# A change to a kernel

A Trainium2 kernel in Tile. Each change is traced through the code before it is run; then its result is given, and at the end why.

## The inputs

From the reference program:

~~~python
D_MODEL = 2048
BATCH = 1
SEQ = 256
DEPTH = 2
N_MIXERS = 2
N_CONV_LAYERS = (DEPTH + 1) // 2
N_GLA_LAYERS = DEPTH // 2
CONV_WIDTH = 31
GLA_HEADS = 4
GLA_DK = D_MODEL // 2
GLA_DV = D_MODEL
GLA_HEAD_K = GLA_DK // GLA_HEADS
GLA_HEAD_V = GLA_DV // GLA_HEADS
GLA_GATE_RANK = 16
GLA_GATE_TAU = 16.0
GLA_CHUNK = 64
GLA_IN_WIDTH = 2 * GLA_DK + 2 * GLA_DV + GLA_GATE_RANK
D_FF = -(-8 * D_MODEL // (3 * 256)) * 256
N_MOD = 6
EPS = 1e-6
kernel_name = "hybrid_conformerconv_gla_sandwich_adaln"
_drawn_inputs = setup_inputs
def setup_inputs(seed: int = 0) -> dict:
    key = jax.random.key(seed)
    ks = iter(jax.random.split(key, 32))
    D = D_MODEL
    def nrm(shape, scale):
        return jax.random.normal(next(ks), shape, jnp.float32) * scale
    def gain(shape):
        return 1.0 + nrm(shape, 0.02)
    return {
        "x": nrm((BATCH, SEQ, D), 1.0),
        "c": nrm((BATCH, D), 1.0),
        "w_ada": nrm((DEPTH, D, N_MOD * D), D ** -0.5),
        "b_ada": nrm((DEPTH, N_MOD * D), 0.02),
        "pre_mix_g": gain((DEPTH, D)),
        "post_mix_g": gain((DEPTH, D)),
        "pre_ffn_g": gain((DEPTH, D)),
        "post_ffn_g": gain((DEPTH, D)),
        "conv_w_pw1": nrm((N_CONV_LAYERS, D, 2 * D), D ** -0.5),
        "conv_b_pw1": nrm((N_CONV_LAYERS, 2 * D), 0.02),
        "conv_w_dw": nrm((N_CONV_LAYERS, CONV_WIDTH, D), CONV_WIDTH ** -0.5),
        "conv_b_dw": nrm((N_CONV_LAYERS, D), 0.02),
        "conv_ln_g": gain((N_CONV_LAYERS, D)),
        "conv_ln_b": nrm((N_CONV_LAYERS, D), 0.02),
        "conv_w_pw2": nrm((N_CONV_LAYERS, D, D), D ** -0.5),
        "conv_b_pw2": nrm((N_CONV_LAYERS, D), 0.02),
        "gla_w_in": nrm((N_GLA_LAYERS, D, GLA_IN_WIDTH), D ** -0.5),
        "gla_w_gate_up": nrm((N_GLA_LAYERS, GLA_GATE_RANK, GLA_DK), GLA_GATE_RANK ** -0.5),
        "gla_b_gate": nrm((N_GLA_LAYERS, GLA_DK), 0.02),
        "gla_norm_g": gain((N_GLA_LAYERS, GLA_DV)),
        "gla_w_out": nrm((N_GLA_LAYERS, GLA_DV, D), GLA_DV ** -0.5),
        "ffn_w_in": nrm((DEPTH, D, 2 * D_FF), D ** -0.5),
        "ffn_w_out": nrm((DEPTH, D_FF, D), D_FF ** -0.5),
    }
def setup_inputs(seed=0):
    import zlib
    import numpy as np
    out = dict(_drawn_inputs(seed))
    spreads = {}
    factors = {'post_mix_g': 3.116,
     'post_ffn_g': 3.977,
     'conv_b_pw1': 4.207,
     'conv_ln_g': 3.003,
     'gla_b_gate': 8.0,
     'gla_norm_g': 179.471,
     'conv_ln_b': 4.084,
     'conv_b_pw2': 2.7}
    for name, (base, spread) in spreads.items():
        noise = np.random.default_rng([zlib.crc32(name.encode()), seed]).standard_normal(out[name].shape)
        drawn = base * np.exp(spread * noise) if base else spread * noise
        out[name] = __import__('jax').numpy.asarray(drawn.astype(out[name].dtype))
    for name, factor in factors.items():
        out[name] = (out[name] * factor).astype(out[name].dtype)
    return out
~~~

## The kernel

This version passes the check below. Lines that stand in the diff are not repeated here, as marked.

~~~python
from contextlib import ExitStack
import concourse.bass as bass
import concourse.tile as tile
from concourse import mybir
from concourse._compat import with_exitstack
F32 = mybir.dt.float32
F32R = mybir.dt.float32r
I8 = mybir.dt.int8
AF = mybir.ActivationFunctionType
ALU = mybir.AluOpType
PSUM = bass.MemoryType.PSUM
P = 128
D = 2048
KD = D // P
T = 256
FF = 5632
KF = FF // P
KH = KF // 2
WIDTH = 31
PAD = WIDTH - 1
HEADS = 4
DK = 1024
KK = DK // P
RANK = 16
EPS = 1e-6
# ... lines 26 to 32 stand in the diff
PW1_OBS = [ob for i in range(KD) for ob in (i, KD + i)]
AQK_OBS = [2 * KK] + [ob for h in range(HEADS) for ob in (2 * h, 2 * h + 1, KK + 2 * h, KK + 2 * h + 1)]
def ffn_in_obs(half):
# ... lines 36 to 42 stand in the diff
    "wo": block_order(list(range(KD)), KD, 0),
}
for _l in range(2):
    ORDERS[f"in{_l}0"] = block_order(ffn_in_obs(0), KD, GROUP)
    ORDERS[f"in{_l}1"] = block_order(ffn_in_obs(1), KD, 0)
    for _h in range(2):
        ORDERS[f"out{_l}{_h}"] = block_order(list(range(KD)), KH, 0)
def spread(main, extra):
    out, done = [], 0
    for i, m in enumerate(main):
        out.append(m)
        want = (i + 1) * len(extra) // len(main)
        out.extend(extra[done:want])
        done = want
    return out
def tile_order():
    def w(name):
# ... lines 60 to 67 stand in the diff
    return order
COLS = {}
_at = 0
# ... lines 71 to 77 stand in the diff
NCOLS = _at
@with_exitstack
def trunk(ctx: ExitStack, tc: tile.TileContext, a: dict, out: bass.AP):
    nc = tc.nc
    const = ctx.enter_context(tc.tile_pool(name="const", bufs=1))
    rawp = ctx.enter_context(tc.tile_pool(name="rawp", bufs=5))
    hip = ctx.enter_context(tc.tile_pool(name="hip", bufs=4))
    lop = ctx.enter_context(tc.tile_pool(name="lop", bufs=4))
    tmp = ctx.enter_context(tc.tile_pool(name="tmp", bufs=2))
    ps = ctx.enter_context(tc.tile_pool(name="ps", bufs=4, space=PSUM))
# ... lines 88 to 101 stand in the diff
        return par[:, COLS[name][0] + i : COLS[name][0] + i + n]
    ones = const.tile([P, P], F32, tag="ones", name="ones")
    nc.vector.memset(ones, 1.0)
    mean_w = const.tile([P, P], F32, tag="mean_w", name="mean_w")
    nc.vector.memset(mean_w, 1.0 / D)
    inv_d = mean_w[:, 0:1]
    inv_e = const.tile([P, 1], F32, tag="inv_e", name="inv_e")
    nc.vector.memset(inv_e, HEADS / D)
    mhalf = const.tile([P, 2], F32, tag="mhalf", name="mhalf")
    nc.vector.memset(mhalf, -0.5)
    mod = const.tile([P, 2 * 6 * KD], F32, tag="mod", name="mod")
    der = const.tile([P, 8, KD], F32, tag="der", name="der")
# ... lines 114 to 153 stand in the diff
            lo = lop.tile([P, HALF * P], F32R, tag="lo", name=f"lo{state['emitted']}")
            nc.scalar.copy(hi, part)
            eng.tensor_tensor(out=lo, in0=part, in1=hi.bitcast(F32), op=ALU.subtract)
            halves[state["emitted"]] = (hi, lo)
            state["emitted"] += 1
    def pump(upto):
        while state["emitted"] <= upto and state["next"] < len(order):
            pump_one()
    def next_half():
# ... lines 163 to 168 stand in the diff
        for idx, (ob, k) in enumerate(ORDERS[name]):
            if idx % HALF == 0:
                w_hi, w_lo = next_half()
            if ob not in live:
                live[ob] = [ps.tile([P, 512], F32, tag="mm", name=f"{name}_{ob}")[:, :T], 0]
            acc, n = live[ob]
            s = slice((idx % HALF) * P, (idx % HALF + 1) * P)
            x_hi, x_lo = act(k)
            nc.tensor.matmul(acc, w_hi[:, s], x_hi, start=n == 0, stop=False)
            nc.tensor.matmul(acc, w_hi[:, s], x_lo, start=False, stop=False)
            nc.tensor.matmul(acc, w_lo[:, s], x_hi, start=False, stop=n == kts - 1)
            live[ob][1] = n + 1
            if n == kts - 1:
                live.pop(ob)
                on_done(ob, acc)
                if step is not None:
                    step()
    def h_act(k):
        return h_hi[:, k, :], h_lo[:, k, :]
    def sum_sq(ssp, sq, w, first, last):
        for t in range(2):
            nc.tensor.matmul(
                ssp[:, t : t + 1], sq[:, t * P : (t + 1) * P], w,
                start=first and t == 0, stop=last, skip_group_check=True,
# ... lines 193 to 254 stand in the diff
            nc.vector.memset(u[:, :PAD], 0.0)
        mean = ps2.tile([P, 512], F32, tag="rb", name="mean")[:, :T]
        first = {}
        def conv_done(ob, acc):
            if ob < KD:
                first[ob] = acc
                return
            b = ob - KD
            xa = first.pop(b)
            sg = cv.tile([P, T], F32, tag="sg", name=f"sg{b}", bufs=2)
            nc.scalar.activation(out=sg, in_=acc, func=AF.Sigmoid, bias=col("conv_b_pw1", ob))
            u = up[b % 3]
            nc.vector.scalar_tensor_tensor(
                out=u[:, PAD:], in0=xa, scalar=col("conv_b_pw1", b), in1=sg, op0=ALU.add, op1=ALU.mult
# ... lines 269 to 275 stand in the diff
                        out=o, in0=u[:, w : w + T], scalar1=cw, scalar2=col("conv_b_dw", b), op0=ALU.mult, op1=ALU.add
                    )
                elif w == 1:
                    nc.vector.tensor_scalar(out=o, in0=u[:, w : w + T], scalar1=cw, scalar2=None, op0=ALU.mult)
                else:
# ... lines 281 to 287 stand in the diff
        product("pw1", KD, h_act, conv_done)
        ssl = new_ss("ssl")
        for k in range(KD):
            nc.vector.tensor_tensor(out=uc[:, k, :], in0=uc[:, k, :], in1=mean, op=ALU.subtract)
            sq = new_sq(f"l_sq{k}")
            nc.scalar.square(sq, uc[:, k, :])
# ... lines 294 to 330 stand in the diff
                    i = ob - KF
                    g = gates.pop(i)
# ... lines 333 to 357 stand in the diff
        nc.vector.memset(sc0, 0.0)
        nc.vector.memset(sc1, 0.0)
        vt = y.rearrange("p (t k) n -> p t (k n)", t=2)
        with tc.tile_pool(name="scores", bufs=1) as sp:
            wgu = sp.tile([RANK, DK], F32, tag="wgu", name="wgu")
            nc.sync.dma_start(out=wgu, in_=a["wgu"])
            at = sp.tile([P, T], F32, tag="at", name="at")
            bc = sp.tile([P, KK, T], F32, tag="bc", name="bc")
            gm = y[:, :KK, :]
            keep = sp.tile([P, T], F32, tag="keep", name="keep")
            nc.vector.memset(keep, 1.0)
            work = []
            def gates():
                nc.scalar.preload_act_table_set("natural_log_exp_and_others")
                for j in range(KK):
                    z = ps2.tile([P, 512], F32, tag="acc", name=f"z{j}", bufs=2)[:, :T]
                    nc.tensor.matmul(z, wgu[:, j * P : (j + 1) * P], at[:RANK, :], start=True, stop=True)
                    bg = col("gla_b_gate", j)
                    nc.scalar.activation(out=bc[:, j, :], in_=z, func=AF.Abs, bias=bg)
                    nc.vector.tensor_scalar(
                        out=gm[:, j, :], in0=z, scalar1=bg, scalar2=0.0, op0=ALU.add, op1=ALU.min
                    )
                nc.scalar.activation(out=bc, in_=bc, func=AF.Exp, scale=-1.0)
                nc.scalar.activation(out=bc, in_=bc, func=AF.Ln, bias=1.0)
                nc.vector.tensor_tensor(out=gm, in0=gm, in1=bc, op=ALU.subtract)
                for j in range(KK):
                    nc.vector.tensor_tensor_scan(
                        out=bc[:, j, :], data0=keep, data1=gm[:, j, :], initial=0.0, op0=ALU.mult, op1=ALU.add
                    )
            qk = {}
            def level(h, s):
                q, k = qk[h]
                n = 2 * T // (2 * s)
                src = bc[:, 2 * h : 2 * h + 2, :].rearrange("p k (m s) -> p (k m) s", s=2 * s)
                e = sp.tile([P, 2, T], F32, tag="e", name=f"e{h}_{s}", bufs=3)
                ev = e.rearrange("p k (m s) -> p (k m) s", s=2 * s)
                nc.vector.tensor_tensor(
                    out=ev, in0=src, in1=src[:, :, s - 1 : s].to_broadcast([P, n, 2 * s]), op=ALU.subtract
                )
                for w, sgn, m in ((slice(0, s), -1.0, k), (slice(s, 2 * s), 1.0, q)):
                    nc.scalar.activation(out=ev[:, :, w], in_=ev[:, :, w], func=AF.Exp, scale=sgn / 16.0)
                    mv = m.rearrange("p k (m s) -> p (k m) s", s=2 * s)
                    nc.vector.tensor_tensor(out=ev[:, :, w], in0=ev[:, :, w], in1=mv[:, :, w], op=ALU.mult)
                sps = ps2.tile([P, 512], F32, tag="acc", name=f"s{h}_{s}", bufs=2)
                if s == P:
                    for j in range(2):
                        nc.tensor.matmul(sps[:, :P], e[:, j, :P], e[:, j, P:], start=j == 0, stop=j == 1)
                    nc.scalar.copy(sc0[:, h, P:], sps[:, :P])
                    return
                merge(h, sps, e, e, {64: 0, 32: 1, 16: 2, 8: 3, 4: 4, 2: 5, 1: 6}[s])
            def merge(h, sps, lhs, rhs, m):
                for t in range(2):
                    c = slice(t * P, (t + 1) * P)
                    for j in range(2):
                        nc.tensor.matmul(sps[:, c], lhs[:, j, c], rhs[:, j, c], start=j == 0, stop=j == 1)
                nc.vector.copy_predicated(sc0[:, h, :P], masks[:, m, :], sps[:, :P])
                nc.vector.copy_predicated(sc1[:, h, :], masks[:, m, :], sps[:, P:T])
            def diagonal(h):
                q, k = qk[h]
                sps = ps2.tile([P, 512], F32, tag="acc", name=f"s{h}_0", bufs=2)
                merge(h, sps, k, q, 7)
            def aqk_done(ob, acc):
                if ob == 2 * KK:
                    nc.scalar.copy(at[:RANK, :], acc[:RANK, :])
                    gates()
                    return
                h = (ob % KK) // 2
                if h not in qk:
                    qk[h] = [
                        sp.tile([P, 2, T], F32, tag=tag, name=f"{tag}{h}", bufs=HEADS) for tag in ("q", "k")
                    ]
                which = ob // KK
                nc.scalar.activation(
                    out=qk[h][which][:, ob % 2, :], in_=acc, func=AF.Copy, scale=1.0 if which else 0.0625
                )
                if which and ob % 2:
                    work.extend((h, s) for s in (128, 64, 32, 16, 8, 4, 2, 1, 0))
            def step(n=1):
                for _ in range(n):
                    if work:
                        h, s = work.pop(0)
                        if s:
                            level(h, s)
                        else:
                            diagonal(h)
            product("aqk", KD, h_act, aqk_done, step)
            accs = {}
            for idx, (ob, k) in enumerate(ORDERS["v"]):
                if idx % HALF == 0:
                    w_hi, w_lo = next_half()
                if ob % 4:
                    continue
                g = ob // 4
                if k == 0:
                    accs = [ps.tile([P, 512], F32, tag="mm", name=f"v{g}_{t}") for t in range(2)]
                s = slice((idx % HALF) * P, (idx % HALF + 4) * P)
                for t in range(2):
                    c = slice(t * P, (t + 1) * P)
                    nc.tensor.matmul(accs[t], h_hi[:, k, c], w_hi[:, s], start=k == 0, stop=False)
                    nc.tensor.matmul(accs[t], h_hi[:, k, c], w_lo[:, s], start=False, stop=False)
                    nc.tensor.matmul(accs[t], h_lo[:, k, c], w_hi[:, s], start=False, stop=k == KD - 1)
                if k == KD - 1:
                    for t in range(2):
                        nc.scalar.copy(vt[:, t, g * 512 : (g + 1) * 512], accs[t])
                if k % 2:
                    step()
            step(len(work))
        with tc.tile_pool(name="og", bufs=1) as op:
            o_hi = op.tile([P, KD, T], F32R, tag="o_hi", name="o_hi")
            o_lo = op.tile([P, KD, T], F32R, tag="o_lo", name="o_lo")
# ... lines 468 to 474 stand in the diff
                    nc.tensor.matmul(po, vt[:, 0, e], sc0[:, h, :], start=True, stop=False)
# ... lines 476 to 510 stand in the diff
    from concourse.bass_utils import run_bass_kernel_spmd
    f = {k: np.asarray(v) for k, v in inputs.items()}
    def tiles(w, name):
        seq = np.array(ORDERS[name])
        k, n = w.shape
        blocks = w.reshape(k // P, P, n // P, P)[seq[:, 1], :, seq[:, 0], :]
        t = blocks.reshape(len(seq) // TILE, TILE, P, P).transpose(0, 2, 1, 3)
        return np.ascontiguousarray(t).reshape(len(seq) // TILE, P, TILE * P)
    def columns(v):
        return v.reshape(-1, P).T
# ... lines 521 to 534 stand in the diff
        m[:, n, :] = (i > j) & ((i // (2 * s)) == (j // (2 * s))) & ((i // s) != (j // s))
    m[:, 7, :] = i == j
    arr["masks"] = m
    arr["ident"] = np.eye(P, dtype=np.float32)
    arr["pw1"] = tiles(f["conv_w_pw1"][0], "pw1")
    arr["pw2"] = tiles(f["conv_w_pw2"][0], "pw2")
    w_in = f["gla_w_in"][0]
    aqk = np.zeros((D, 2 * DK + P), w_in.dtype)
    aqk[:, : 2 * DK] = w_in[:, : 2 * DK]
    aqk[:, 2 * DK : 2 * DK + RANK] = w_in[:, 2 * DK + 2 * D :]
    arr["aqk"] = tiles(aqk, "aqk")
    arr["v"] = tiles(w_in[:, 2 * DK : 2 * DK + D], "v")
    arr["r"] = tiles(w_in[:, 2 * DK + D : 2 * DK + 2 * D], "r")
    arr["wo"] = tiles(f["gla_w_out"][0], "wo")
    arr["wgu"] = np.ascontiguousarray(f["gla_w_gate_up"][0])
    for l in range(2):
        for h in range(2):
            arr[f"in{l}{h}"] = tiles(f["ffn_w_in"][l], f"in{l}{h}")
            arr[f"out{l}{h}"] = tiles(f["ffn_w_out"][l][h * KH * P : (h + 1) * KH * P], f"out{l}{h}")
    nc = bacc.Bacc("TRN2", target_bir_lowering=False, num_devices=1)
    arrays, aps = {}, {}
    for name, v in arr.items():
        arrays[f"in_{name}_dram"] = v
        aps[name] = nc.dram_tensor(f"in_{name}_dram", v.shape, mybir.dt.from_np(v.dtype), kind="ExternalInput").ap()
    out = nc.dram_tensor("out_0_dram", (P, KD, T), F32, kind="ExternalOutput").ap()
    with tile.TileContext(nc) as tc:
        trunk(tc, aps, out)
    res = run_bass_kernel_spmd(nc, [arrays], core_ids=[0])
    got = np.asarray(res.results[0]["out_0_dram"])
    return np.ascontiguousarray(got.transpose(2, 1, 0).reshape(1, T, D))
~~~

## The check

Each version is built for the chip and then run in the instruction-level simulator with its race detector on. The run must end, and the outputs must be finite and agree with the reference within bounds. A version can fail by a data race, a semaphore race, a deadlock, NaN or inf, wrong values, a read of memory that it has not written, or a refusal by the build. The simulator fills memory that was never written with NaN and refuses most reads of bytes that still belong to an earlier tile. Tile gives a tile its slot at its first write; tiles of one tag take their slots in the order in which the code first writes them, while other ready work may be reordered; a deadlock over slots is found when the kernel is built.

## Change 1, to the kernel above

~~~diff
--- before.py
+++ after.py
@@ -26,7 +26,9 @@
 GROUP = 4
 TILE = 16
 HALF = 8
+POOL_TILES = 4
 SH1, SC1, GT1, SH2, SC2, GT2 = range(6)
+PE_CHUNKS = (GT1, SC2, SH2)
 def block_order(obs, kt, group):
     head, rest = obs[:group], obs[group:]
     return [(ob, k) for k in range(kt) for ob in head] + [(ob, k) for ob in rest for k in range(kt)]
@@ -36,7 +38,7 @@
     return [ob for i in range(half * KH, (half + 1) * KH) for ob in (i, KF + i)]
 ORDERS = {
     "pw1": block_order(PW1_OBS, KD, GROUP),
-    "pw2": block_order(list(range(KD)), KD, 0),
+    "pw2": block_order(list(range(KD)), KD, GROUP),
     "aqk": block_order(AQK_OBS, KD, GROUP),
     "v": [(4 * g + j, k) for g in range(4) for k in range(KD) for j in range(4)],
     "r": block_order(list(range(KD)), KD, 0),
@@ -60,8 +62,18 @@
         return [("w", name, i) for i in range(len(ORDERS[name]) // TILE)]
     def ada(layer, *chunks):
         return [("ada", layer, c * KD + i) for c in chunks for i in range(KD)]
-    order = ada(0, SC1, SH1) + w("pw1") + ada(0, GT1) + w("pw2") + ada(0, SC2, SH2)
-    order += spread(w("in00") + w("out00") + w("in01") + w("out01"), ada(0, GT2) + ada(1, SC1, SH1, GT1))
+    def adap(*chunks):
+        return [("adap", PE_CHUNKS.index(c), k) for c in chunks for k in range(KD)]
+    pw1, pw2 = w("pw1"), w("pw2")
+    late = adap(*PE_CHUNKS)
+    order = ada(0, SC1)
+    order[2:2] = [("par", 0, 0)]
+    order[4:4] = [("x", 0, 0)]
+    order += spread(ada(0, SH1), pw1[:GROUP])
+    order += spread(pw1[GROUP:], late[:28]) + late[28:36]
+    order += spread(pw2, late[36:])
+    ffn0 = w("in00") + w("out00") + w("in01") + w("out01")
+    order += spread(ffn0, ada(0, GT2) + ada(1, SC1, SH1, GT1) + [("masks", 0, 0)])
     order += w("aqk") + w("v")
     order += spread(w("r") + w("wo"), ada(1, SC2, SH2))
     order += spread(w("in10") + w("out10") + w("in11") + w("out11"), ada(1, GT2))
@@ -71,7 +83,7 @@
 for _name, _n in [
     ("pre_mix_g", 2 * KD), ("post_mix_g", 2 * KD), ("pre_ffn_g", 2 * KD), ("post_ffn_g", 2 * KD),
     ("conv_b_pw1", 2 * KD), ("conv_b_dw", KD), ("conv_ln_g", KD), ("conv_ln_b", KD), ("conv_b_pw2", KD),
-    ("gla_norm_g", KD), ("gla_b_gate", KK), ("b_ada", 2 * 6 * KD), ("conv_w_dw", KD * WIDTH),
+    ("gla_norm_g", KD), ("gla_b_gate", KK), ("b_ada", 2 * 6 * KD),
 ]:
     COLS[_name] = (_at, _n)
     _at += _n
@@ -88,14 +100,15 @@
     ps2 = ctx.enter_context(tc.tile_pool(name="ps2", bufs=1, space=PSUM))
     cb = const.tile([P, D], F32, tag="cb", name="cb")
     nc.sync.dma_start(out=cb, in_=a["c"].to_broadcast([P, D]))
-    x = const.tile([P, KD, T], F32, tag="x", name="x")
-    nc.sync.dma_start(out=x, in_=a["x"])
-    par = const.tile([P, NCOLS], F32, tag="par", name="par")
-    nc.sync.dma_start(out=par, in_=a["par"])
-    masks = const.tile([P, 8, P], I8, tag="masks", name="masks")
+    cc = const.tile([P, KD], F32, tag="cc", name="cc")
+    nc.sync.dma_start(out=cc, in_=a["ccol"])
     ident = const.tile([P, P], F32, tag="ident", name="ident")
     nc.sync.dma_start(out=ident, in_=a["ident"])
+    x = const.tile([P, KD, T], F32, tag="x", name="x")
+    par = const.tile([P, NCOLS], F32, tag="par", name="par")
+    masks = const.tile([P, 8, P], I8, tag="masks", name="masks")
     nc.scalar.activation(out=cb, in_=cb, func=AF.Silu)
+    nc.scalar.activation(out=cc, in_=cc, func=AF.Silu)
     def col(name, i):
         return par[:, COLS[name][0] + i : COLS[name][0] + i + 1]
     def cols(name, i, n):
@@ -114,40 +127,98 @@
     h_hi = const.tile([P, KD, T], F32R, tag="h_hi", name="h_hi")
     h_lo = const.tile([P, KD, T], F32R, tag="h_lo", name="h_lo")
     y = const.tile([P, KD, T], F32, tag="y", name="y")
-    masks_f = y[:, :4, :].rearrange("p k t -> p (k t)").rearrange("p (m n) -> p m n", m=8)
-    nc.sync.dma_start(out=masks_f, in_=a["masks"])
-    nc.vector.tensor_copy(masks, masks_f)
+    s_y = const.tile([P, T], F32, tag="s_y", name="s_y")
+    s_z = const.tile([P, T], F32, tag="s_z", name="s_z")
+    s_xz = const.tile([P, T], F32, tag="s_xz", name="s_xz")
+    s_xx = const.tile([P, T], F32, tag="s_xx", name="s_xx")
     order = tile_order()
     ahead = 3
     state = {"next": 0, "emitted": 0, "used": 0}
     halves = {}
+    waiting = []
     def modcol(layer, n, k=1):
         at = layer * 6 * KD + n
         return mod[:, at : at + k]
-    def gained(layer, chunk, name):
-        kind = {SC1: 0, GT1: 1, SC2: 2, GT2: 3}[chunk]
-        return der[:, layer * 4 + kind, :], cols(name, layer * KD, KD)
+    def chunk_done(layer, chunk):
+        m = modcol(layer, chunk * KD, KD)
+        kinds = {SC1: (0, "pre_mix_g"), GT1: (1, "post_mix_g"), SC2: (2, "pre_ffn_g"), GT2: (3, "post_ffn_g")}
+        if chunk in kinds:
+            kind, g = kinds[chunk]
+            nc.vector.scalar_tensor_tensor(
+                out=der[:, layer * 4 + kind, :], in0=m, scalar=1.0 if kind in (0, 2) else 0.0,
+                in1=cols(g, layer * KD, KD), op0=ALU.add, op1=ALU.mult,
+            )
+    rows = {}
+    def ada_rows(raw, n, k):
+        if k == 0:
+            rows[n] = ps2.tile([P, 512], F32, tag="ss", name=f"ada{n}")
+        for j in range(4):
+            nc.tensor.matmul(
+                rows[n][32 * j : 32 * j + 1, :], cc[:, k : k + 1], raw[:, j * 512 : (j + 1) * 512],
+                start=k == 0, stop=k == KD - 1,
+            )
+        if k < KD - 1:
+            return
+        got = rows.pop(n)
+        flat = rawp.tile([P, TILE * P], F32, tag="raw", name=f"flat{n}")
+        for j in range(4):
+            r = slice(32 * j, 32 * j + 1)
+            if j % 2:
+                nc.vector.tensor_copy(flat[:1, j * 512 : (j + 1) * 512], got[r, :])
+            else:
+                nc.scalar.copy(flat[:1, j * 512 : (j + 1) * 512], got[r, :])
+        pc = ps2.tile([P, 512], F32, tag="ss", name=f"adac{n}")
+        for b in range(KD):
+            nc.tensor.matmul(
+                pc[:, b : b + 1], flat[:1, b * P : (b + 1) * P], ones[:1, 0:1],
+                start=True, stop=True,
+            )
+        chunk = PE_CHUNKS[n]
+        nc.vector.tensor_tensor(
+            out=modcol(0, chunk * KD, KD), in0=pc[:, :KD], in1=cols("b_ada", chunk * KD, KD), op=ALU.add
+        )
+        chunk_done(0, chunk)
+    def run_waiting(upto):
+        while waiting and waiting[0][0] <= upto:
+            waiting.pop(0)[1]()
     def pump_one():
         kind, name, i = order[state["next"]]
         state["next"] += 1
+        if kind == "x":
+            nc.sync.dma_start(out=x, in_=a["x"])
+            return
+        if kind == "par":
+            nc.sync.dma_start(out=par, in_=a["par"])
+            return
         raw = rawp.tile([P, TILE * P], F32, tag="raw", name=f"raw{state['next']}")
+        if kind == "masks":
+            mv = raw[:, : 8 * P].rearrange("p (m n) -> p m n", m=8)
+            nc.sync.dma_start(out=mv, in_=a["masks"])
+            nc.vector.tensor_copy(masks, mv)
+            return
+        if kind == "adap":
+            nc.sync.dma_start(out=raw, in_=a["w_ada_d"][name, i])
+            waiting.append((state["emitted"], lambda: ada_rows(raw, name, i)))
+            return
         if kind == "ada":
             nc.sync.dma_start(out=raw, in_=a["w_ada"][name, i])
             nc.vector.scalar_tensor_tensor(
                 out=raw, in0=raw, scalar=1.0, in1=cb, op0=ALU.mult, op1=ALU.mult, accum_out=modcol(name, i)
             )
-            if i % KD == KD - 1:
-                chunk = i // KD
-                m = modcol(name, chunk * KD, KD)
-                nc.vector.tensor_tensor(out=m, in0=m, in1=cols("b_ada", name * 6 * KD + chunk * KD, KD), op=ALU.add)
-                gains = {SC1: "pre_mix_g", GT1: "post_mix_g", SC2: "pre_ffn_g", GT2: "post_ffn_g"}
-                if chunk in gains:
-                    d, g = gained(name, chunk, gains[chunk])
-                    plus = 1.0 if chunk in (SC1, SC2) else 0.0
-                    nc.vector.scalar_tensor_tensor(out=d, in0=m, scalar=plus, in1=g, op0=ALU.add, op1=ALU.mult)
+            if i % KD == KD - 1 or (name, i // KD) == (0, SH1):
+                first = i if i // KD == SH1 and name == 0 else i - KD + 1
+                m = modcol(name, first, i + 1 - first)
+                nc.vector.tensor_tensor(
+                    out=m, in0=m, in1=cols("b_ada", name * 6 * KD + first, i + 1 - first), op=ALU.add
+                )
+                if i % KD == KD - 1:
+                    chunk_done(name, i // KD)
+            if (name, i // KD) == (0, SH1):
+                modulate(i % KD, rbx, 0, 0, SH1)
             return
         nc.sync.dma_start(out=raw, in_=a[name][i])
-        eng = nc.gpsimd if name in ("pw1", "pw2") else nc.vector
+        on_pool = name in ("pw1", "pw2") or (name in ("in00", "in10", "aqk") and i < POOL_TILES)
+        eng = nc.gpsimd if on_pool else nc.vector
         for j in range(2):
             part = raw[:, j * HALF * P : (j + 1) * HALF * P]
             hi = hip.tile([P, HALF * P], F32R, tag="hi", name=f"hi{state['emitted']}")
@@ -163,6 +234,7 @@
         i = state["used"]
         state["used"] += 1
         pump(i + ahead)
+        run_waiting(i)
         return halves.pop(i)
     def product(name, kts, act, on_done, step=None):
         live = {}
@@ -193,62 +265,100 @@
             )
     def new_ss(name):
         return ps2.tile([P, 512], F32, tag="ss", name=name)[:, :2]
-    def rstd(ssp, name):
-        r0 = tmp.tile([P, 2], F32, tag="r0", name=f"{name}_r0")
-        nc.vector.tensor_scalar(out=r0, in0=ssp, scalar1=EPS, scalar2=None, op0=ALU.add)
-        r1 = tmp.tile([P, 2], F32, tag="r1", name=f"{name}_r1")
-        nc.gpsimd.tensor_tensor(out=r1, in0=r0, in1=mhalf, op=ALU.pow)
-        dg = tmp.tile([P, 2, P], F32, tag="dg", name=f"{name}_dg")
-        nc.vector.tensor_tensor(
-            out=dg,
-            in0=ident.unsqueeze(1).to_broadcast([P, 2, P]),
-            in1=r1.unsqueeze(2).to_broadcast([P, 2, P]),
-            op=ALU.mult,
-        )
-        rb = ps2.tile([P, 512], F32, tag="rb", name=f"{name}_rb")[:, :T]
+    def power(src, name):
+        r = tmp.tile([P, 2], F32, tag="r1", name=f"{name}_r1", bufs=4)
+        nc.gpsimd.tensor_tensor(out=r, in0=src, in1=mhalf, op=ALU.pow)
+        return r
+    def spread_tokens(rs, name):
+        n = len(rs)
+        dg = tmp.tile([P, 2 * n, P], F32, tag="dg", name=f"{name}_dg", bufs=1)
+        for j, r in enumerate(rs):
+            nc.vector.tensor_tensor(
+                out=dg[:, 2 * j : 2 * j + 2, :],
+                in0=ident.unsqueeze(1).to_broadcast([P, 2, P]),
+                in1=r.unsqueeze(2).to_broadcast([P, 2, P]),
+                op=ALU.mult,
+            )
+        rb = ps2.tile([P, 512], F32, tag="rb", name=f"{name}_rb")[:, : n * T]
         nc.tensor.matmul(rb, ones, dg.rearrange("p a b -> p (a b)"), start=True, stop=True)
         return rb
+    def rstd(ssp, name):
+        r0 = tmp.tile([P, 2], F32, tag="r0", name=f"{name}_r0", bufs=4)
+        nc.vector.tensor_scalar(out=r0, in0=ssp, scalar1=EPS, scalar2=None, op0=ALU.add)
+        return spread_tokens([power(r0, name)], name)
     def new_sq(name):
         return tmp.tile([P, T], F32, tag="sq", name=name, bufs=3)
     def split(src, hi, lo):
         nc.scalar.copy(hi, src)
         nc.vector.tensor_tensor(out=lo, in0=src, in1=hi.bitcast(F32), op=ALU.subtract)
-    def modulated(rb, layer, kind, chunk):
+    def modulate(k, rb, layer, kind, chunk):
+        t = tmp.tile([P, T], F32, tag="t", name=f"mt{layer}{kind}{k}", bufs=4)
+        sh = modcol(layer, chunk * KD + k)
+        nc.vector.scalar_tensor_tensor(
+            out=t, in0=x[:, k, :], scalar=der[:, layer * 4 + kind, k : k + 1], in1=rb, op0=ALU.mult, op1=ALU.mult
+        )
+        nc.scalar.activation(out=h_hi[:, k, :], in_=t, func=AF.Identity, bias=sh)
+        nc.vector.scalar_tensor_tensor(
+            out=h_lo[:, k, :], in0=t, scalar=sh, in1=h_hi[:, k, :].bitcast(F32), op0=ALU.add, op1=ALU.subtract
+        )
+    def grow(total, term, first):
+        if first:
+            nc.vector.tensor_copy(total, term)
+        else:
+            nc.vector.tensor_tensor(out=total, in0=total, in1=term, op=ALU.add)
+    def square_into(total, src, name, first, **kw):
+        if first:
+            nc.scalar.activation(out=total, in_=src, func=AF.Square, **kw)
+            return
+        sq = new_sq(name)
+        nc.scalar.activation(out=sq, in_=src, func=AF.Square, **kw)
+        nc.vector.tensor_tensor(out=total, in0=total, in1=sq, op=ALU.add)
+    def gather(ob, name):
+        z = y[:, ob, :]
+        square_into(s_z, z, f"{name}_z{ob}", ob == 0)
+        if ob == 0:
+            nc.vector.tensor_tensor(out=s_xz, in0=z, in1=x[:, ob, :], op=ALU.mult)
+        else:
+            t = tmp.tile([P, T], F32, tag="t", name=f"{name}_xz{ob}", bufs=4)
+            nc.vector.tensor_tensor(out=t, in0=z, in1=x[:, ob, :], op=ALU.mult)
+            nc.vector.tensor_tensor(out=s_xz, in0=s_xz, in1=t, op=ALU.add)
+        square_into(s_xx, x[:, ob, :], f"{name}_x{ob}", ob == 0)
+    def junction(name, layer, kind, chunk):
+        mm = ps2.tile([P, 512], F32, tag="ss", name=f"{name}_m")[:, :8]
+        for j, s in enumerate((s_xx, s_y, s_z, s_xz)):
+            sum_sq(mm[:, 2 * j : 2 * j + 2], s, inv_d, j == 0, True)
+        m = tmp.tile([P, 8], F32, tag="m", name=f"{name}_ms", bufs=1)
+        nc.vector.tensor_copy(m, mm)
+        r0 = tmp.tile([P, 2], F32, tag="r0", name=f"{name}_r0", bufs=4)
+        nc.vector.tensor_scalar(out=r0, in0=m[:, 2:4], scalar1=EPS, scalar2=None, op0=ALU.add)
+        ry = power(r0, f"{name}y")
+        e = tmp.tile([P, 2], F32, tag="r0", name=f"{name}_e", bufs=4)
+        nc.vector.tensor_tensor(out=e, in0=m[:, 4:6], in1=ry, op=ALU.mult)
+        nc.vector.scalar_tensor_tensor(out=e, in0=m[:, 6:8], scalar=2.0, in1=e, op0=ALU.mult, op1=ALU.add)
+        nc.vector.tensor_tensor(out=e, in0=e, in1=ry, op=ALU.mult)
+        nc.vector.tensor_tensor(out=e, in0=e, in1=m[:, 0:2], op=ALU.add)
+        nc.vector.tensor_scalar(out=e, in0=e, scalar1=0.0, scalar2=EPS, op0=ALU.max, op1=ALU.add)
+        rx = power(e, f"{name}x")
+        both = spread_tokens([ry, rx], name)
+        pump(state["used"])
+        run_waiting(state["used"])
         for k in range(KD):
-            t = tmp.tile([P, T], F32, tag="t", name=f"mt{layer}{kind}{k}", bufs=3)
-            sh = modcol(layer, chunk * KD + k)
-            nc.vector.scalar_tensor_tensor(
-                out=t, in0=x[:, k, :], scalar=der[:, layer * 4 + kind, k : k + 1], in1=rb, op0=ALU.mult, op1=ALU.mult
-            )
-            nc.scalar.activation(out=h_hi[:, k, :], in_=t, func=AF.Identity, bias=sh)
-            nc.vector.scalar_tensor_tensor(
-                out=h_lo[:, k, :], in0=t, scalar=sh, in1=h_hi[:, k, :].bitcast(F32), op0=ALU.add, op1=ALU.subtract
-            )
-    def update(rb, layer, kind, name, last):
-        ssp = None if last else new_ss(name)
-        for k in range(KD):
-            t = tmp.tile([P, T], F32, tag="t", name=f"{name}_t{k}", bufs=3)
-            nc.vector.scalar_tensor_tensor(
-                out=t, in0=y[:, k, :], scalar=der[:, layer * 4 + kind, k : k + 1], in1=rb, op0=ALU.mult, op1=ALU.mult
-            )
-            nc.vector.tensor_tensor(out=x[:, k, :], in0=x[:, k, :], in1=t, op=ALU.add)
-            if last:
-                if k % 4 == 3:
-                    nc.sync.dma_start(out=out[:, k - 3 : k + 1, :], in_=x[:, k - 3 : k + 1, :])
-            else:
-                sq = new_sq(f"{name}_sq{k}")
-                nc.scalar.square(sq, x[:, k, :])
-                sum_sq(ssp, sq, inv_d, k == 0, k == KD - 1)
-        return ssp
+            nc.vector.tensor_tensor(out=y[:, k, :], in0=y[:, k, :], in1=both[:, :T], op=ALU.mult)
+            nc.vector.tensor_tensor(out=x[:, k, :], in0=x[:, k, :], in1=y[:, k, :], op=ALU.add)
+            modulate(k, both[:, T:], layer, kind, chunk)
+    ssx = None
+    pump(-1)
+    while order[state["next"]][0] != "w" and order[state["next"]] != ("ada", 0, SH1 * KD):
+        pump_one()
     ssx = new_ss("ssx")
     for k in range(KD):
         sq = new_sq(f"x_sq{k}")
         nc.scalar.square(sq, x[:, k, :])
         sum_sq(ssx, sq, inv_d, k == 0, k == KD - 1)
     rbx = rstd(ssx, "nx")
-    pump(0)
-    modulated(rbx, 0, 0, SH1)
     with tc.tile_pool(name="conv", bufs=1) as cv:
+        dw = cv.tile([P, KD, WIDTH], F32, tag="dw", name="dw")
+        nc.sync.dma_start(out=dw, in_=a["dw"])
         uc = cv.tile([P, KD, T], F32, tag="uc", name="uc")
         up = [cv.tile([P, PAD + T], F32, tag=f"up{i}", name=f"up{i}") for i in range(3)]
         for u in up:
@@ -269,7 +379,7 @@
             )
             ca = ps2.tile([P, 512], F32, tag="acc", name=f"ca{b}", bufs=2)
             for w in range(WIDTH):
-                cw = col("conv_w_dw", b * WIDTH + w)
+                cw = dw[:, b, w : w + 1]
                 o = ca[:, (w % 2) * T : (w % 2 + 1) * T]
                 if w == 0:
                     nc.vector.tensor_scalar(
@@ -281,7 +391,7 @@
                     nc.vector.scalar_tensor_tensor(
                         out=o, in0=u[:, w : w + T], scalar=cw, in1=o, op0=ALU.mult, op1=ALU.add
                     )
-            half = tmp.tile([P, T], F32, tag="t", name=f"cs{b}", bufs=3)
+            half = tmp.tile([P, T], F32, tag="t", name=f"cs{b}", bufs=4)
             nc.scalar.copy(half, ca[:, T:])
             nc.vector.tensor_tensor(out=uc[:, b, :], in0=ca[:, :T], in1=half, op=ALU.add)
             nc.tensor.matmul(mean, mean_w, uc[:, b, :], start=b == 0, stop=b == KD - 1)
@@ -294,37 +404,29 @@
             sum_sq(ssl, sq, inv_d, k == 0, k == KD - 1)
         rbl = rstd(ssl, "nl")
         for k in range(KD):
-            t = tmp.tile([P, T], F32, tag="t", name=f"lt{k}", bufs=3)
+            t = tmp.tile([P, T], F32, tag="t", name=f"lt{k}", bufs=4)
             nc.vector.scalar_tensor_tensor(
                 out=t, in0=uc[:, k, :], scalar=col("conv_ln_g", k), in1=rbl, op0=ALU.mult, op1=ALU.mult
             )
             nc.scalar.activation(out=t, in_=t, func=AF.Silu, bias=col("conv_ln_b", k))
             split(t, h_hi[:, k, :], h_lo[:, k, :])
-        ssy = new_ss("ssy0")
         def pw2_done(ob, acc):
-            sq = new_sq(f"p_sq{ob}")
-            nc.scalar.activation(out=sq, in_=acc, func=AF.Square, bias=col("conv_b_pw2", ob))
+            b = col("conv_b_pw2", ob)
             nc.vector.tensor_scalar(
-                out=y[:, ob, :], in0=acc, scalar1=col("conv_b_pw2", ob), scalar2=None, op0=ALU.add
-            )
-            sum_sq(ssy, sq, inv_d, ob == 0, ob == KD - 1)
+                out=y[:, ob, :], in0=acc, scalar1=b, scalar2=der[:, 1, ob : ob + 1], op0=ALU.add, op1=ALU.mult
+            )
+            square_into(s_y, acc, f"p_y{ob}", ob == 0, bias=b)
+            gather(ob, "p")
         product("pw2", KD, h_act, pw2_done)
-    def mix_to_ffn(ssy, layer):
-        rb = rstd(ssy, f"my{layer}")
-        ss = update(rb, layer, 1, f"mu{layer}", False)
-        rb2 = rstd(ss, f"mx{layer}")
-        pump(state["used"])
-        modulated(rb2, layer, 2, SH2)
     def ffn(layer):
         with tc.tile_pool(name=f"ffn{layer}", bufs=1) as fp:
             m_hi = fp.tile([P, KH, T], F32R, tag="m_hi", name=f"m_hi{layer}")
             m_lo = fp.tile([P, KH, T], F32R, tag="m_lo", name=f"m_lo{layer}")
-            ssy = None
             for half in range(2):
                 gates = {}
                 def in_done(ob, acc):
                     if ob < KF:
-                        g = fp.tile([P, T], F32, tag="g", name=f"g{layer}{ob}", bufs=2)
+                        g = tmp.tile([P, T], F32, tag="t", name=f"g{layer}{ob}", bufs=4)
                         nc.scalar.activation(out=g, in_=acc, func=AF.Silu)
                         gates[ob] = g
                         return
@@ -333,25 +435,20 @@
                     nc.vector.tensor_tensor(out=g, in0=acc, in1=g, op=ALU.mult)
                     split(g, m_hi[:, i - half * KH, :], m_lo[:, i - half * KH, :])
                 product(f"in{layer}{half}", KD, h_act, in_done)
-                if half == 1:
-                    ssy = new_ss(f"ssf{layer}")
                 def out_done(ob, acc):
+                    yo = y[:, ob, :]
                     if half == 0:
-                        nc.scalar.copy(y[:, ob, :], acc)
+                        nc.scalar.copy(yo, acc)
                         return
-                    nc.vector.tensor_tensor(out=y[:, ob, :], in0=acc, in1=y[:, ob, :], op=ALU.add)
-                    sq = new_sq(f"f_sq{layer}{ob}")
-                    nc.scalar.square(sq, y[:, ob, :])
-                    sum_sq(ssy, sq, inv_d, ob == 0, ob == KD - 1)
+                    nc.vector.tensor_tensor(out=yo, in0=acc, in1=yo, op=ALU.add)
+                    square_into(s_y, yo, f"f_y{layer}{ob}", ob == 0)
+                    nc.scalar.activation(out=yo, in_=yo, func=AF.Copy, scale=der[:, 4 * layer + 3, ob : ob + 1])
+                    if layer == 0:
+                        gather(ob, f"f{layer}")
                 product(f"out{layer}{half}", KH, lambda k: (m_hi[:, k, :], m_lo[:, k, :]), out_done)
-        return ssy
-    mix_to_ffn(ssy, 0)
-    ssf = ffn(0)
-    rb = rstd(ssf, "fy0")
-    ss = update(rb, 0, 3, "fu0", False)
-    rb2 = rstd(ss, "fx0")
-    pump(state["used"])
-    modulated(rb2, 1, 0, SH1)
+    junction("j0", 0, 2, SH2)
+    ffn(0)
+    junction("j1", 1, 0, SH1)
     with tc.tile_pool(name="gla", bufs=1) as gp:
         sc0 = gp.tile([P, HEADS, T], F32, tag="sc0", name="sc0")
         sc1 = gp.tile([P, HEADS, P], F32, tag="sc1", name="sc1")
@@ -468,7 +565,7 @@
             on = {}
             def attend(h):
                 ssp = new_ss(f"sso{h}")
-                o = op.tile([P, 4, T], F32, tag="o", name=f"o{h}", bufs=2)
+                o = [op.tile([P, T], F32, tag="o", name=f"o{h}{j}", bufs=6) for j in range(4)]
                 for j in range(4):
                     e = slice((4 * h + j) * P, (4 * h + j + 1) * P)
                     po = ps2.tile([P, 512], F32, tag="acc", name=f"po{h}{j}", bufs=2)[:, :T]
@@ -476,35 +573,42 @@
                     nc.tensor.matmul(po[:, P:], vt[:, 1, e], sc1[:, h, :], start=False, stop=True)
                     sq = new_sq(f"o_sq{h}{j}")
                     nc.scalar.square(sq, po)
-                    nc.vector.tensor_copy(o[:, j, :], po)
+                    nc.vector.tensor_copy(o[j], po)
                     sum_sq(ssp, sq, inv_e, j == 0, j == 3)
                 rbo = rstd(ssp, f"no{h}")
                 for j in range(4):
                     nc.vector.scalar_tensor_tensor(
-                        out=o[:, j, :], in0=o[:, j, :], scalar=col("gla_norm_g", 4 * h + j), in1=rbo,
+                        out=o[j], in0=o[j], scalar=col("gla_norm_g", 4 * h + j), in1=rbo,
                         op0=ALU.mult, op1=ALU.mult,
                     )
                 on[h] = o
             def r_done(ob, acc):
-                sr = tmp.tile([P, T], F32, tag="t", name=f"sr{ob}", bufs=3)
+                sr = tmp.tile([P, T], F32, tag="t", name=f"sr{ob}", bufs=4)
                 nc.scalar.activation(out=sr, in_=acc, func=AF.Silu)
-                nc.vector.tensor_tensor(out=sr, in0=sr, in1=on[ob // 4][:, ob % 4, :], op=ALU.mult)
+                nc.vector.tensor_tensor(out=sr, in0=sr, in1=on[ob // 4][ob % 4], op=ALU.mult)
                 split(sr, o_hi[:, ob, :], o_lo[:, ob, :])
                 if ob % 4 == 1 and ob // 4 + 1 < HEADS:
                     attend(ob // 4 + 1)
             attend(0)
             product("r", KD, h_act, r_done)
-            ssy = new_ss("ssy1")
             def wo_done(ob, acc):
-                sq = new_sq(f"w_sq{ob}")
-                nc.scalar.square(sq, acc)
-                nc.vector.tensor_copy(y[:, ob, :], acc)
-                sum_sq(ssy, sq, inv_d, ob == 0, ob == KD - 1)
+                nc.scalar.activation(out=y[:, ob, :], in_=acc, func=AF.Copy, scale=der[:, 5, ob : ob + 1])
+                square_into(s_y, acc, f"w_y{ob}", ob == 0)
+                gather(ob, "w")
             product("wo", KD, lambda k: (o_hi[:, k, :], o_lo[:, k, :]), wo_done)
-    mix_to_ffn(ssy, 1)
-    ssf = ffn(1)
-    rb = rstd(ssf, "fy1")
-    update(rb, 1, 3, "fu1", True)
+    junction("j2", 1, 2, SH2)
+    ffn(1)
+    ss = new_ss("ss_end")
+    sum_sq(ss, s_y, inv_d, True, True)
+    rb = rstd(ss, "end")
+    rs = tmp.tile([P, T], F32, tag="t", name="end_rs", bufs=4)
+    nc.scalar.copy(rs, rb)
+    for eng, by, blocks in ((nc.vector, rb, range(0, 10)), (nc.gpsimd, rs, range(10, KD))):
+        for k in blocks:
+            eng.tensor_tensor(out=y[:, k, :], in0=y[:, k, :], in1=by, op=ALU.mult)
+            eng.tensor_tensor(out=x[:, k, :], in0=x[:, k, :], in1=y[:, k, :], op=ALU.add)
+            if k % 2:
+                nc.sync.dma_start(out=out[:, k - 1 : k + 1, :], in_=x[:, k - 1 : k + 1, :])
 def kernel(**inputs):
     import numpy as np
     import concourse.bacc as bacc
@@ -521,14 +625,14 @@
     arr = {}
     arr["x"] = np.ascontiguousarray(f["x"][0].T.reshape(KD, P, T).transpose(1, 0, 2))
     arr["c"] = f["c"].reshape(1, D)
+    arr["ccol"] = np.ascontiguousarray(f["c"].reshape(KD, P).T)
+    arr["w_ada_d"] = np.stack([f["w_ada"][0][:, c * D : (c + 1) * D].reshape(KD, P, D) for c in PE_CHUNKS])
     arr["w_ada"] = np.ascontiguousarray(f["w_ada"].transpose(0, 2, 1)).reshape(2, 6 * KD, P, D)
     par = np.empty((P, NCOLS), f["x"].dtype)
     for name, (at, n) in COLS.items():
-        if name == "conv_w_dw":
-            par[:, at : at + n] = f[name][0].reshape(WIDTH, KD, P).transpose(2, 1, 0).reshape(P, n)
-        else:
-            par[:, at : at + n] = columns(f[name])
+        par[:, at : at + n] = columns(f[name])
     arr["par"] = par
+    arr["dw"] = np.ascontiguousarray(f["conv_w_dw"][0].reshape(WIDTH, KD, P).transpose(2, 1, 0))
     i, j = np.meshgrid(np.arange(P), np.arange(P))
     m = np.zeros((P, 8, P), np.float32)
     for n, s in enumerate((64, 32, 16, 8, 4, 2, 1)):
~~~

### Trace

1. The hunks, in order.
- Constants: `POOL_TILES`, `PE_CHUNKS = (GT1, SC2, SH2)`. `pw2` now has a head group of 4.
- `tile_order`: adds `par`, `x`, `masks` and `adap` items. `ada(1, GT2)` stays spread over the last FFN.
- `COLS` loses `conv_w_dw`. New tile `cc`; loads of `x`, `par`, `masks` move; `s_y`, `s_z`, `s_xz`, `s_xx` are new.
- `chunk_done`, `ada_rows` (tag `ss`, tag `raw`), the `waiting` queue, and a new `pump_one`.
- `next_half` calls `run_waiting`. `power`, `spread_tokens` (tags `r1`, `dg`, `rb`), `modulate`, `gather` and `junction` are new; `update` goes.
- Start: a pump loop, then `dw` in the conv pool. `pw2_done`, `out_done` and `wo_done` scale by `der` at evacuation.
- `o` becomes six single blocks; the tail is split over two engines; host arrays `ccol`, `w_ada_d`, `dw` are added.

2. Start. `pump(-1)` does nothing. The loop pumps `ada(0, SC1)` with `par` and `x` inserted, and stops at `("ada", 0, 0)`. `par` arrives before chunk SC1's bias add, and `x` before `ssx`. At half 0, `pump(3)` emits SH1 items 0..3, a weight tile, 4..7, a weight tile. Half 0 needs k = 0, 1. At half 3, `pump(6)` has reached item 15, while half 7 is the first to need k = 14, 15. `rbx` holds `rb` only until those reads, before `mean` writes it. This closes.

3. `ada_rows`. M = 1, outputs at partitions 0, 32, 64, 96 of one bank, 512 fp32 columns each. Each j is its own quadrant, so one `first_mm` does not clear another's bits; the Trainium skill's PSUM page gives the region as bank × written quadrants. The copies read exactly the four written rows and write `flat[:1]`; `pc[:, b]` reads only `flat[:1]`. Repeated `start=True` in one bank clears bits, not data, and each group is a single matmul. The layout `w_ada_d[c, k, p, col]` matches `cc[p, k]`. The lambda captures one call's locals, so late binding does no harm.

4. Can `raw` (5 slots) and `ss` (1 slot) lock? `late[j]` for j < 28 has mark 10+2j. Row group 0 ends at half 40; only `late[16]` of the next group is then waiting. At half 61, `pump(64)` pops `late[27..35]` and pw2 tile 0; half 63 adds pw2 tile 1. These nine run at half 64, after `ssl` in the code. `ssl` needs group 1's bank, which needs `late[27..31]` and then `flat1`. Before `flat1` in tag order stand `late[32..35]`, which hold four slots for group 2, and two weight tiles. The weight tiles pass one after another through the fifth slot, since halves 64..67 fit the four `hi` slots left by 60..63. Then `flat1` fits, group 1's bank frees, `ssl` runs, then `adac1`, then group 2. No cycle, with no slot to spare.

5. Group 2's last item has mark 96 and runs in junction j0 by `run_waiting(96)`, after `mm` in the code. Its matmul does not need `mm`; two in00 tiles precede `flat2` and free themselves. This closes before SH2 is read.

6. Junction arithmetic: columns are xx 0:2, y 2:4, z 4:6, xz 6:8. `e` becomes (z·ry + 2xz)·ry + xx, the mean square of x + ry·z. `start` is set only for the first of eight columns; the others find clear bits and overwrite. `rb` takes 2·256 = 512 columns, one bank.

7. Space in the FFN: const about 83,550 bytes, raw 40,960, hi and lo 32,768, tmp about 9,500, `m_hi`/`m_lo` 45,056. The sum is about 211,840 against about 212,800 (about 208 KiB), so it fits, narrowly. PSUM: 4 + rb + ss + 2 acc = 8 banks.

8. Gains are now read at block evacuation, earlier than before. Who writes each `der` row first?
- `pw2_done` reads `der[:, 1]`: GT1 finishes at half 40, and pw2 begins at 64.
- Layer 0 `out_done` reads `der[:, 3]`: `ada(0, GT2)` is the first 16 of 65 extras over 132 tiles, done near tile 33, inside in00.
- `wo_done` reads `der[:, 5]`: layer 1's GT1 is within ffn0's extras. It is written.
- Layer 1 `out_done` reads `der[:, 4 * layer + 3, ...]`, row 7.

9. Row 7 in detail. The order is `spread(w("in10") + w("out10") + w("in11") + w("out11"), ada(1, GT2))`: 44+22+44+22 = 132 tiles and 16 extras, want = (i+1)·16 // 132. The 16th extra comes at i = 131, after the last weight tile. `chunk_done(1, GT2)`, the only writer of row 7, runs only when `i % KD == KD - 1`, that is at this 16th item. out11 is tiles 110..131. Its block 0 finishes after 22 weight blocks, in the third half, while `pump(i + ahead)` has reached about tile 112 or 113: 113·16 // 132 = 13 extras. So `nc.scalar.activation(out=yo, in_=yo, func=AF.Copy, scale=der[:, 7, 0:1])` is traced before any write of row 7.

10. Could something else fill it? `der` is a `bufs=1` constant with no memset in the printed lines, and layer 0 writes rows 0..3 only. The old code read row 7 in `update(rb, 1, 3, "fu1", True)`, after the whole product, when every extra had been pumped. The activation in `out_done` stands outside `if layer == 0`, so layer 1 takes it. Tile orders the later write behind this read, so no schedule supplies the value. The suspicion holds.

11. Remaining places. `masks` is the last extra of ffn0, before aqk. `o` blocks: six slots, each freed by `r_done` in order. The tail gives GpSimd `rs` from SBUF, not PSUM. Layer 1's SC2 and SH2 finish while wo is pumped, before j2.

12. Weighing. The slot chain in step 4 is tight but runs through. The read of `der` row 7 before its write is certain on every schedule. NaN in the output would only be its result, so the read of unwritten memory is forecast as the first failure.

Verdict before the run: it reads memory that it has not written, or goes out of bounds (chance of passing: 4 in 100).

### Result

The version read memory that it had not written, or went out of bounds.

~~~text
RuntimeError: Attempt to read data for sbuf tensor der_96 (id: 17) accessed memory that's uninitialized
~~~

## Trying a fix

Step 9 found this fault: the uninitialized bytes of `der_96` are row 7 of `der`, read by layer 1's `out_done` before `chunk_done(1, GT2)`. The `ada(1, GT2)` items have to end before `w("out11")`, keeping the gain at evacuation; 96 and id 17 merely identify the tensor.

~~~diff
--- before.py
+++ after.py
@@ -77,5 +77,5 @@
     order += w("aqk") + w("v")
     order += spread(w("r") + w("wo"), ada(1, SC2, SH2))
-    order += spread(w("in10") + w("out10") + w("in11") + w("out11"), ada(1, GT2))
+    order += spread(w("in10") + w("out10") + w("in11"), ada(1, GT2)) + w("out11")
     return order
 COLS = {}
~~~

The 16 extras now spread over 44 + 22 + 44 = 110 tiles, and the 16th follows the last in11 tile. `pump_one` must pass it before any out11 tile, so row 7 is written before the first layer 1 gain read. Weight order and tile sizes stay. These `raw` tiles free themselves after one vector operation. The remaining risk is a wrong value in the junctions or the tail that the first failure hid. Chance of passing: 90 in 100.

The patched version passed the check.

The run confirms the cure: row 7 of `der` is written before any layer 1 gain read, and the outputs agree in the simulator (the patched version was not run on a chip). Three of the 16 loads, the 14th to the 16th, stood among or after the `out11` tiles; now none does, while the gain stays at evacuation. Ending the items before `w("out11")` is sufficient, not necessary as the try had it: the 16th only has to be pumped before block 0 of `out11` is evacuated, in the third half of `out11`. No other printed order line needs mending: rows 3 and 5 are written well before their blocks.

## Why change 1 failed

The deciding rule, that a value is written in program order before it is read, comes from the code; Tile orders a later write behind the read and cannot supply the value. Before the change, `update(rb, 1, 3, "fu1", True)` read the gain after the whole product, when every extra had been pumped. A chip (not run) would scale `y` by whatever bytes SBUF held, giving wrong output.

The trace in hindsight. Steps 9 and 10 decided it, and both hold. Their reach, recounted: the last extra is pumped at half 261 counted from the start of `in10`, so blocks 0 to 13 of `out11` are evacuated before the write in program order and only 14 and 15 after it. The patched version keeps the slot chain of step 4 and the narrow space of step 7, so both doubts close for the build and the simulator. Step 10 rested partly on the printed lines for the absence of a memset, which the message confirms.

To carry over. When a scale is moved from a final pass into a per-block evacuation, find the item in the streaming order that writes the scale and check that it is pumped before the first evacuation that reads what it writes, not merely before the product ends.
